# A change to a kernel

A Trainium2 kernel in Tile for eight cores. Each change is traced through the code before it is run; then its result is given, and at the end why.

## The inputs

From the reference program:

~~~python
D_MODEL = 2048
BATCH = 1
SEQ = 256
DEPTH = 2
N_MIXERS = 2
N_LAYERS_A = (DEPTH + 1) // 2
N_LAYERS_B = DEPTH // 2
CHUNK = 128
SGU_WIDTH = D_MODEL
SGU_GROUP = 128
SGU_HEADS = SGU_WIDTH // SGU_GROUP
SSM_WIDTH = D_MODEL
SSM_GROUP = 16
SSM_HEADS = SSM_WIDTH // SSM_GROUP
SSM_STATE = 64
DT_MIN = 1e-3
DT_MAX = 1e-1
FFN_HIDDEN = 5632
CONV_WIDTH = 3
EPS = 1e-6
kernel_name = 'hybrid_sgu_s5_convffn'
_first_inputs = setup_float32
~~~

The reference program's inputs, by name, type and shape, before any split over the cores:

~~~text
x: bfloat16 [1, 256, 2048]
norm_mix_g: bfloat16 [2, 2048]
norm_ffn_g: bfloat16 [2, 2048]
a_w_in: bfloat16 [1, 2048, 4096]
a_g_v: bfloat16 [1, 2048]
a_w_s: bfloat16 [1, 16, 128, 128]
a_b_s: bfloat16 [1, 16, 128]
a_w_out: bfloat16 [1, 2048, 2048]
b_w_in: bfloat16 [1, 2048, 2048]
b_a_re: bfloat16 [1, 128, 64]
b_a_im: bfloat16 [1, 128, 64]
b_log_dt: bfloat16 [1, 128]
b_b_re: bfloat16 [1, 128, 64, 16]
b_b_im: bfloat16 [1, 128, 64, 16]
b_c_re: bfloat16 [1, 128, 16, 64]
b_c_im: bfloat16 [1, 128, 16, 64]
b_d: bfloat16 [1, 2048]
b_w_glu: bfloat16 [1, 2048, 4096]
f_w_up: bfloat16 [2, 2048, 11264]
f_conv_w: bfloat16 [2, 3, 11264]
f_conv_b: bfloat16 [2, 11264]
f_w_down: bfloat16 [2, 5632, 2048]
final_g: bfloat16 [2048]
~~~

## The kernel

This version passes the check below. Parts that the changes do not touch are left out, as marked.

~~~python
import math
from concourse import mybir
import concourse.bass as bass
from concourse.masks import make_identity
BF = mybir.dt.bfloat16
F16 = mybir.dt.float16
F32 = mybir.dt.float32
I32 = mybir.dt.int32
ALU = mybir.AluOpType
ACTF = mybir.ActivationFunctionType
AX = mybir.AxisListType
ET = mybir.EngineType
G8 = [list(range(8))]
EPS = 1e-6
ALLAX = ("core_a", "core_b", "hbm")
HID = 704
FH = 5632
SQD = math.sqrt(2048.0)
TINY = 1e-30
US_TOP = 32768.0
def input_shard_spec():
    return {
# ... lines 23 to 37 left out
def kernel(tc, ins, outs):
    nc = tc.nc
    out = outs[0]
    V, S, P, T = nc.vector, nc.scalar, nc.gpsimd, nc.tensor
# ... lines 42 to 46 left out
    ):
        def psm(shape, dt=F32, name="pm"):
            return pm.tile(shape, dt, name=name, tag="pm")
        def psd(shape, dt=F32, name="pd"):
            return pd.tile(shape, dt, name=name, tag="pd")
        def const(shape, dt, name):
            return cp.tile(shape, dt, name=name)
        def work(shape, dt, name, tag=None, bufs=2):
            return kp.tile(shape, dt, name=name, tag=tag or name, bufs=bufs)
        pid = nc.sync.partition_id()
        bufN = [const([128, 8, 2, 130], F16, f"bufN{h}") for h in range(4)]
        bufH = [[const([128, 8, 2, 128], BF, f"bufH{h}{s}") for s in range(3)] for h in range(2)]
        NST = 8
# ... lines 60 to 88 left out
        wA = const([128, 16, 768], BF, "wA")
# ... lines 90 to 92 left out
        dn = const([128, 8, 6, 256], BF, "dn")
        def carver(flat):
            at = [0]
            def carve(shape, dt):
                n = math.prod(shape) * (2 if dt in (F32, I32) else 1)
                a = flat[:, at[0]:at[0] + n]
                at[0] += n
                assert at[0] <= flat.shape[1], at
                if dt != BF:
                    a = a.bitcast(dt)
                if len(shape) == 1:
                    return a
                names = "abcde"[:len(shape)]
                return a.rearrange(f"p ({' '.join(names)}) -> p {' '.join(names)}", **dict(zip(names, shape)))
# ... lines 107 to 110 left out
        def wload(dst, src, depth=4):
            i = nc.sync.dma_start(dst, src)
            if len(pend) >= depth:
                tc.add_manual_dep(i.ins, pend[-depth].ins.name, mybir.DependencyInfo(mybir.DependencyClass.Sync, mybir.DependencyReason.DATA), reason="paced weights")
            pend.append(i)
        kpc = lambda a: a.rearrange("(k p) c -> p k c", p=128)
        def load_up(l, depth, part=slice(0, 4)):
            wu = ins["f_w_up"]
            for dst, c0, n in ((up0[:, :, 0:256], 0, 256), (up0[:, :, 256:512], FH, 256), (upg, 256, 448), (upv, FH + 256, 448))[part]:
                ks = 4 if n == 256 else 2
                for k0 in range(0, 16, ks):
                    wload(dst[:, k0:k0 + ks, :], kpc(wu[l, 128 * k0:128 * (k0 + ks), bass.ds(pid * HID + c0, n)]), depth)
        def load_dn(l, depth):
            wd = ins["f_w_down"][l].rearrange("(r q) c -> q r c", r=8)
            for i in range(6):
                n = 128 if i < 5 else 64
                for r in range(0, 8, 4):
                    wload(dn[0:n, r:r + 4, i, :], wd[128 * i:128 * i + n, r:r + 4], depth)
# ... lines 129 to 131 left out
        for i, nm in enumerate(("norm_mix_g", "norm_ffn_g")):
# ... lines 133 to 151 left out
        P.dma_start(a3[:, 0, :], ins["b_a_re"][0].rearrange("(q e) p -> q (e p)", e=2))
        P.dma_start(a3[:, 1, :], ins["b_a_im"][0].rearrange("(q e) p -> q (e p)", e=2))
        P.dma_start(ldt[:], ins["b_log_dt"][0].rearrange("(q e) -> q e", e=2))
        P.dma_start(gr[6:8, :], ins["b_d"][0, :].rearrange("(k p) -> k p", p=128))
        xsh = in_upv([2, 256], BF)
        nc.sync.dma_start(xsh, xin[0, :, bass.ds(pid * 256, 256)].rearrange("(h p) c -> p h c", p=128))
        braw = in_dn([2, 8, 16], BF)
        craw = in_dn([2, 2, 64], BF)
        gfo = const([128, 256], BF, "gfo")
        cwr = in_dn([768], BF)[0:16]
        fcw, fcb = ins["f_conv_w"], ins["f_conv_b"]
        for i, (nm, l) in enumerate((("norm_ffn_g", 0), ("norm_mix_g", 1), ("norm_ffn_g", 1))):
            nc.sync.dma_start(gr[2 * i:2 * i + 2, :], ins[nm][l, bass.ds(pid * 256, 256)].rearrange("(k p) -> k p", p=128))
        nc.sync.dma_start(cwr[0:12, 0:704], fcw[:].rearrange("l v (g c) -> (l v g) c", g=2)[:, bass.ds(pid * HID, 704)])
        nc.sync.dma_start(cwr[12:16, 0:704], fcb[:].rearrange("l (g c) -> (l g) c", g=2)[:, bass.ds(pid * HID, 704)])
        for ri, nm in enumerate(("re", "im")):
            nc.sync.dma_start(braw[:, ri], ins["b_b_" + nm][0].rearrange("(q e) p c -> (e p) q c", e=2))
            nc.sync.dma_start(craw[:, ri], ins["b_c_" + nm][0].rearrange("(t g) c p -> (g c) t p", t=2))
        nc.sync.dma_start(gfo[:], ins["final_g"][bass.ds(pid * 256, 256)].partition_broadcast(128))
        for k0 in range(0, 16, 4):
            wload(wA[:, k0:k0 + 4, 512:768], kpc(ins["a_w_out"][0, 128 * k0:128 * k0 + 512, :]), 3)
        load_up(0, 3, slice(0, 3))
        with (
            tc.collective(replica_groups=G8, shared_outs=[b[:] for b in shared], sems=48) as cc,
            tc.manual_schedule(engines={ET.PE, ET.DVE, ET.Activation, ET.Pool}),
        ):
            nsem = [0]
            def allgather(dst, src, pat):
                sem = cc.sems[nsem[0]]
                nsem[0] += 1
                inc = cc.remote_dma_broadcast_einops(dst, src, remote_sem=sem, repeat=pat)
                cc.wait_inc(sem, inc, acquire=[dst])
            nst = [0]
            def gather_stat(st):
                g = gst[nst[0] % NST]
                nst[0] += 1
                allgather(g[:], st, "R p f -> S p R f")
                return g[:].rearrange("p r f -> p (r f)")
            def rsq(src, name):
                r = work([128, 1], F32, name)
                P.tensor_tensor(r[:], src, mhalf[:], op=ALU.pow)
                return r
            def bcast_cols(r, scale, pool=psd):
                dg = work([128, 128], F32, "dg", tag="m5", bufs=6)
                V.tensor_scalar(dg[:], idf[:], r, scale, op0=ALU.mult, op1=ALU.mult)
                ps = pool([128, 128], name="rb")
                T.matmul(ps[:], onf[:], dg[:], start=True, stop=True)
                return ps
            def warm(n):
                ps = psm([128, 4, 128], name="warm")
                for _ in range(n):
                    T.matmul(ps[:], idb[:], idb[:].unsqueeze(1).to_broadcast([128, 4, 128]), start=True, stop=True)
            xT, xsc = [], []
            xss = [work([128, 2], F32, "xss") for h in range(2)]
            def x_r(h, s1):
                r = rsq(s1, "xrr")
                dgb = work([128, 128], BF, "xdg")
                V.tensor_scalar(dgb[:], idb[:], r[:], None, op0=ALU.mult)
                r16 = work([128, 1], BF, "xr16")
                V.tensor_copy(r16[:], r[:])
                return r, r16, dgb
            def x_sc(r, r16):
                rc = work([128, 1], F32, "xrc")
                V.reciprocal(rc[:], r16[:])
                V.tensor_scalar(rc[:], rc[:], r[:], gmx[:, 0:1], op0=ALU.mult, op1=ALU.mult)
                xsc.append(rc)
            def x_turn(h, dgb):
                t = plain(bufH[h][0]).bitcast(F16).rearrange("p (k t) -> p k t", k=16)
                for q in range(4):
                    ps = psd([128, 4, 128])
                    for i in range(4):
                        k = 4 * q + i
                        T.matmul(ps[:, i, :], xr[h][:, 128 * k:128 * k + 128], dgb[:], start=True, stop=True)
                    for i in range(1):
                        S.activation(t[:, 4 * q + i, :], ps[:, i, :], ACTF.Copy, scale=g16[:, 4 * q + i:4 * q + i + 1])
                    V.tensor_tensor(t[:, 4 * q + 1:4 * q + 4, :], ps[:, 1:4, :], g16[:, 4 * q + 1:4 * q + 4].unsqueeze(2).to_broadcast([128, 3, 128]), op=ALU.mult)
                xT.append(t)
            j1 = plain(bufH[0][1])
            S.activation(j1[:, 0:1024], xr[0][:, 0:1024], ACTF.Square, scale=1.0 / SQD, accum_out=xss[0][:, 0:1])
            j2 = plain(bufH[0][2])
            V.scalar_tensor_tensor(j2[:, 0:1024], xr[0][:, 1024:2048], 1.0 / 2048, xr[0][:, 1024:2048], op0=ALU.mult, op1=ALU.mult, accum_out=xss[0][:, 1:2])
            s1 = work([128, 1], F32, "xs1")
            V.scalar_tensor_tensor(s1[:], xss[0][:, 0:1], EPS, xss[0][:, 1:2], op0=ALU.add, op1=ALU.add)
            S.activation(j1, xr[1], ACTF.Square, scale=1.0 / SQD, accum_out=xss[1][:, 0:1])
            ga64 = const([64, 1], F32, "ga64")
            V.tensor_reduce(ga64[:], gr4[:], op=ALU.max, axis=AX.X, apply_absolute_value=True)
            ps = psm([1, 64])
            T.transpose(ps[:], ga64[:], idf[0:64, 0:64])
            ps16 = psm([128, 16], BF)
            T.transpose(ps16[:], gr4[0:16, :], idb[0:16, 0:16])
            gm1 = const([1, 4], F32, "gm1")
            V.tensor_reduce(gm1[:], ps[:].rearrange("p (g k) -> p g k", k=16), op=ALU.max, axis=AX.X)
            V.tensor_scalar(gm1[:], gm1[:], TINY, None, op0=ALU.max)
            ps = psm([128, 4])
            T.matmul(ps[:], onf[0:1, :], gm1[:], start=True, stop=True)
            x0 = x_r(0, s1[:])
            s1 = work([128, 1], F32, "xs1")
            V.tensor_scalar(s1[:], xss[1][:, 0:1], EPS, None, op0=ALU.add)
            gmx = const([128, 8], F32, "gmx")
            V.tensor_copy(gmx[:, 0:4].rearrange("p (l n) -> p n l", l=2), ps[:].rearrange("p (n l) -> p n l", n=2))
            V.reciprocal(gmx[:, 4:8], gmx[:, 0:4])
            g16 = const([128, 16], F32, "g16")
            V.tensor_scalar(g16[:], ps16[:], gmx[:, 4:5], None, op0=ALU.mult)
            s5 = {}
            def s5_prep():
                xT5 = const([128, 2, 8, 2, 128], BF, "xT5")
                kk = const([128, 8, 2, 128], BF, "kk")
                in_kk = carver(kk[:].rearrange("p n t c -> p (n t c)"))
                af = in_dn([3, 128], F32)[0:8]
                V.tensor_copy(af[:, 0:2, :], a3[:])
                V.tensor_copy(af[:, 2, :].rearrange("q (e p) -> q e p", e=2), ldt[:].unsqueeze(2).to_broadcast([8, 2, 64]))
                ps = psm([128, 3, 8])
                for i in range(3):
# ... lines 265 to 267 left out
                lr, li = pr3[:, 0, :], pr3[:, 1, :]
                dt = const([128, 8], F32, "dt")
                P.tensor_tensor(dt[:], ebase[:].to_broadcast([128, 8]), pr3[:, 2, :], op=ALU.pow)
                yield "dt"
                NM = 9 + 33
                mi32 = const([128, NM], I32, "mi32")
# ... lines 274 to 277 left out
                MAGIC = 12582912.0
                def frac(dst, src, tmp):
                    V.tensor_scalar(tmp, src, MAGIC, None, op0=ALU.add)
                    V.tensor_scalar(tmp, tmp, -MAGIC, None, op0=ALU.add)
                    V.tensor_tensor(dst, src, tmp, op=ALU.subtract)
                sm = lambda nm: const([128, 8], F32, nm)
                dl, f0, tp8 = sm("dl"), sm("f0"), sm("tp8")
                V.tensor_tensor(dl[:], dt[:], lr, op=ALU.mult)
                V.tensor_tensor(f0[:], dt[:], li, op=ALU.mult)
                yield "c"
                V.tensor_scalar(f0[:], f0[:], 1.0 / (2 * math.pi), None, op0=ALU.mult)
                yield "c"
                frac(f0[:], f0[:], tp8[:])
                yield "c"
                ang = const([128, 2, 8, NM], F32, "ang")
                tmpa = in_dn([2, 8, NM], F32)
                V.tensor_tensor(ang[:, 0], f0[:].unsqueeze(2).to_broadcast([128, 8, NM]), mul[:].unsqueeze(1).to_broadcast([128, 8, NM]), op=ALU.mult)
                yield "c"
                V.tensor_scalar(ang[:, 1], ang[:, 0], 0.25, None, op0=ALU.add)
                yield "c"
                frac(ang[:], ang[:], tmpa)
                yield "c"
                mag = const([128, 8, 9], F32, "mag")
                V.memset(mag[:, :, 0:1], 1.0)
                P.tensor_tensor(mag[:, :, 1], ebase[:].to_broadcast([128, 8]), dl[:], op=ALU.pow)
                for n in (1, 2, 4):
                    V.tensor_tensor(mag[:, :, n + 1:2 * n + 1], mag[:, :, 1:n + 1], mag[:, :, n:n + 1].to_broadcast([128, 8, n]), op=ALU.mult)
                yield "mag"
                S.activation(ang[:], ang[:], ACTF.Sin, scale=6.2831850)
                yield "sin"
                pw = const([128, 2, 8, 9], F32, "pw")
                V.tensor_tensor(pw[:, 0], mag[:], ang[:, 1, :, 0:9], op=ALU.mult)
                V.tensor_tensor(pw[:, 1], mag[:], ang[:, 0, :, 0:9], op=ALU.mult)
                rotc = ang[:, 1, :, 9:NM]
                rneg = const([128, 8, 33], F32, "rneg")
                V.tensor_scalar(rneg[:], ang[:, 0, :, 9:NM], -1.0, None, op0=ALU.mult)
                rsn = (rneg[:], ang[:, 0, :, 9:NM])
                smul = const([128, 2, 8, 17], F32, "smul")
                V.memset(smul[:], 0.0)
                for ri in range(2):
                    V.tensor_copy(smul[:, ri, :, 1:17], mag[:, :, 8:9].to_broadcast([128, 8, 16]))
                yield "pw"
                den, am1, q1, q2, qr, qi = sm("den"), sm("am1"), sm("q1"), sm("q2"), sm("qr"), sm("qi")
                ai_ = pw[:, 1, :, 1]
                V.tensor_tensor(den[:], lr, lr, op=ALU.mult)
                V.tensor_tensor(q1[:], li, li, op=ALU.mult)
                V.tensor_tensor(den[:], den[:], q1[:], op=ALU.add)
                V.reciprocal(den[:], den[:])
                V.tensor_scalar(am1[:], pw[:, 0, :, 1], -1.0, None, op0=ALU.add)
                V.tensor_tensor(q1[:], am1[:], lr, op=ALU.mult)
                V.tensor_tensor(q2[:], ai_, li, op=ALU.mult)
                V.tensor_tensor(q1[:], q1[:], q2[:], op=ALU.add)
                V.tensor_tensor(qr[:], q1[:], den[:], op=ALU.mult)
                V.tensor_tensor(q1[:], ai_, lr, op=ALU.mult)
                V.tensor_tensor(q2[:], am1[:], li, op=ALU.mult)
                V.tensor_tensor(q1[:], q1[:], q2[:], op=ALU.subtract)
                V.tensor_tensor(qi[:], q1[:], den[:], op=ALU.mult)
                yield "q"
                bb = in_kk([2, 8, 16], F32)
                bt = in_kk([2, 8, 16], F32)
                b3 = lambda a: a.unsqueeze(2).to_broadcast([128, 8, 16])
                V.tensor_tensor(bt[:, 0], braw[:, 0], b3(qr[:]), op=ALU.mult)
                V.tensor_tensor(bt[:, 1], braw[:, 1], b3(qi[:]), op=ALU.mult)
                V.tensor_tensor(bb[:, 0], bt[:, 0], bt[:, 1], op=ALU.subtract)
                V.tensor_tensor(bt[:, 0], braw[:, 1], b3(qr[:]), op=ALU.mult)
                V.tensor_tensor(bt[:, 1], braw[:, 0], b3(qi[:]), op=ALU.mult)
                V.tensor_tensor(bb[:, 1], bt[:, 0], bt[:, 1], op=ALU.add)
                yield "bb"
                mhp = const([128, 2], F32, "mhp")
                i4 = idf[:].rearrange("p (q e c) -> p q e c", e=2, c=16)
                for e in range(2):
                    V.tensor_reduce(mhp[:, e:e + 1], i4[:, :, e, :], op=ALU.add, axis=AX.XY)
                mpr = const([128, 4], F32, "mpr")
                V.tensor_reduce(mpr[:], idf[:].rearrange("p (q c) -> p q c", c=32), op=ALU.add, axis=AX.X)
                ce = const([128, 2, 2, 128], BF, "ce")
                ps = psm([128, 4, 128], BF)
                for ri in range(2):
                    for t in range(2):
                        cpad = work([128, 2, 64], BF, "cpad")
                        V.tensor_tensor(cpad[:], craw[:, ri, t, :].unsqueeze(1).to_broadcast([128, 2, 64]), mhp[:].unsqueeze(2).to_broadcast([128, 2, 64]), op=ALU.mult)
                        T.transpose(ps[:, 2 * ri + t, :], cpad[:].rearrange("p a b -> p (a b)"), idb[:])
                V.tensor_copy(ce[:].rearrange("p a b c -> p (a b) c"), ps[:])
                cu = in_kk([2, 8, 16], F32)
                ce5 = ce[:].rearrange("p r t (q e c) -> p r (t q) e c", e=2, c=16)
                for e in range(2):
                    for ri in range(2):
                        V.tensor_copy(cu[64 * e:64 * e + 64, ri], ce5[64 * e:64 * e + 64, ri, :, e, :])
                cen = const([128, 2, 128], BF, "cen")
                V.tensor_scalar(cen[:], ce[:, 1], -1.0, None, op0=ALU.mult)
                mhn = const([128, 2], F32, "mhn")
                V.tensor_scalar(mhn[:], mhp[:], -1.0, None, op0=ALU.mult)
                xe = const([128, 2, 8, 8, 32], BF, "xe")
                ye = const([128, 2, 8, 8, 32], BF, "ye")
                tab = xT5[:].rearrange("p r n t c -> p (r n t c)").bitcast(F32).rearrange("p (a n q c) -> p a n q c", a=2, n=8, q=8)
                def power_apply(dst, src, p0, neg):
                    bt4 = lambda a: a.unsqueeze(1).to_broadcast([128, 8, 8, 16])
                    pt4 = lambda ri: pw[:, ri, :, p0:p0 + 8].rearrange("p q n -> p n q").unsqueeze(3).to_broadcast([128, 8, 8, 16])
                    for ri in range(2):
                        ta, tb = tab[:, 0], tab[:, 1]
                        V.tensor_tensor(ta, bt4(src[:, 0]), pt4(ri), op=ALU.mult)
                        yield "p"
                        P.tensor_tensor(tb, bt4(src[:, 1]), pt4(1 - ri), op=ALU.mult)
                        yield "p"
                        P.tensor_tensor(ta, ta, tb, op=ALU.add if ri else ALU.subtract)
                        for e in range(2):
                            S.activation(dst[:, ri, :, :, 16 * e:16 * e + 16], ta, ACTF.Copy, scale=(mhn if neg and ri else mhp)[:, e:e + 1])
                        yield "p"
                s5.update(zip(("rotc", "rsn", "smul", "xT5", "kk", "ye"), (rotc, rsn, smul, xT5, kk, ye)))
                yield "ce"
                yield from power_apply(xe, bb, 0, False)
                yield from power_apply(ye, cu, 1, True)
                for ri in range(2):
                    for n in range(0, 8, 2):
                        ps = psm([128, 4, 128], BF)
                        for a in range(4):
                            T.transpose(ps[:, a, :], xe[:, ri, n + a // 2, 4 * (a % 2):4 * (a % 2) + 4, :].rearrange("p q c -> p (q c)"), idb[:])
                        S.copy(xT5[:, ri, n:n + 2].rearrange("p n t c -> p (n t) c"), ps[:])
                        yield "x"
                for n in range(0, 8, 2):
                    ps = psm([128, 4, 128])
                    for a in range(4):
                        t = a % 2
                        xs = lambda ri: xe[:, ri, n + a // 2, 4 * t:4 * t + 4, :].rearrange("p q c -> p (q c)")
                        T.matmul(ps[:, a, :], xs(0), ce[:, 0, t, :], start=True, stop=False)
                        T.matmul(ps[:, a, :], xs(1), cen[:, t, :], start=False, stop=True)
                    V.tensor_tensor(kk[:, n:n + 2].rearrange("p n t (q c) -> p (n t) q c", c=32), ps[:].rearrange("p a (q c) -> p a q c", c=32),
                                    mpr[:].unsqueeze(1).unsqueeze(3).to_broadcast([128, 4, 4, 32]), op=ALU.mult)
                    yield "k"
            prep = s5_prep()
            def step(n=1):
                for _ in range(n):
                    next(prep, None)
            def step_to(label):
                while next(prep, label) != label:
                    pass
            vt, ut, uvst = [], [], []
            sts = [work([128, 2], F32, "uvst") for h in range(2)]
            def uv_mm(h, c0):
                ps = psm([128, 256], name="psuv")
                for k in range(16):
                    T.matmul(ps[:], xT[h][:, k, :], wA[:, k, c0:c0 + 256], start=k == 0, stop=k == 15)
                return ps
            def u_part(h):
                ps = uv_mm(h, 0)
                u = in_dn([256], F32)
                S.activation(u[:], ps[:], ACTF.Gelu_apprx_tanh, scale=xsc[h][:])
                ut.append(u)
            def u_max(h):
                um = work([128, 1], F32, "um")
                V.tensor_reduce(um[:], ut[h][:], op=ALU.max, axis=AX.X, apply_absolute_value=True)
                V.tensor_scalar(sts[h][:, 1:2], um[:], sbd[:], TINY, op0=ALU.mult, op1=ALU.max)
            def v_part(h):
                v = in_dn([257], F32)
                P.memset(v[:, 256:257], math.sqrt(256 * EPS))
                ps = uv_mm(h, 256)
                S.activation(v[:, 0:256], ps[:], ACTF.Gelu_apprx_tanh, scale=xsc[h][:])
                vj = plain(bufH[1][1 + h]).bitcast(F32)[:, 0:257]
                S.activation(vj, v[:], ACTF.Square, scale=1.0 / SQD, accum_out=sts[h][:, 0:1])
                vt.append(v[:, 0:256])
            def uv_stat(h):
                allgather(gst2[h][:], sts[h][:], "R p f -> S p R f")
            finv = {}
            def spatial(h):
                rv = rsq(reduce1(nc, work, gst2[h][:, :, 0], ALU.add, "vs1"), "rv")
                bd = reduce1(nc, work, gst2[h][:, :, 1], ALU.max, "bd")
                f = work([128, 1], F32, "f")
                V.reciprocal(f[:], bd)
                vr = work([128, 256], F16, "vr", tag="m5", bufs=6)
                V.tensor_scalar(vr[:], vt[h], rv[:], None, op0=ALU.mult)
                V.tensor_scalar(ut[h][:], ut[h][:], f[:], US_TOP, op0=ALU.mult, op1=ALU.mult)
                ps = psm([128, 256], name="pss")
                for i in range(2):
                    T.matmul(ps[:, 128 * i:128 * i + 128], wsT[:, i, :], vr[:, 128 * i:128 * i + 128], start=True, stop=True)
                sg = work([128, 256], F32, "sg", tag="t1k", bufs=5)
                V.tensor_tensor(sg[:], ps[:], gvb[:], op=ALU.mult)
                us = work([128, 256], F16, "us", tag="m5", bufs=6)
                for i in range(2):
                    sl = slice(128 * i, 128 * i + 128)
                    V.scalar_tensor_tensor(us[:, sl], sg[:, sl], bsT[:, i:i + 1], ut[h][:, sl], op0=ALU.add, op1=ALU.mult)
                ps = psm([128, 2, 128], F16, name="pst")
                for i in range(2):
                    T.transpose(ps[:, i, :], us[:, 128 * i:128 * i + 128], idh[:])
                um = work([128, 2, 128], F16, "usm", tag="m5", bufs=6)
                S.copy(um[:], ps[:])
                allgather(usb[h], um[:], "R p m t -> S p R m t")
                ps = bcast_cols(bd, 1.0 / US_TOP)
                fi = in_dn([128], F32)
                S.copy(fi[:], ps[:])
                finv[h] = fi
            x_turn(0, x0[2])
            ps = psm([128, 2], BF)
            T.transpose(ps[:], bsr[:], idb[0:2, 0:2])
            bsT = const([128, 2], F32, "bsT")
            V.tensor_copy(bsT[:], ps[:])
            x1 = x_r(1, s1[:])
            x_sc(*x0[0:2])
            gvm = const([128, 2], F32, "gvm")
            V.tensor_reduce(gvm[:], gvb[:].rearrange("p (h d) -> p h d", h=2), op=ALU.max, axis=AX.X, apply_absolute_value=True)
            wl1 = const([128, 2], F32, "wl1")
            V.tensor_reduce(wl1[:], wsr[:], op=ALU.add, axis=AX.X, apply_absolute_value=True)
            V.scalar_tensor_tensor(wl1[:], wl1[:], 46.0, gvm[:], op0=ALU.mult, op1=ALU.mult)
            bab = const([128, 2], F32, "bab")
            V.tensor_reduce(bab[:], bsT[:].unsqueeze(2), op=ALU.max, axis=AX.X, apply_absolute_value=True)
            V.tensor_tensor(wl1[:], wl1[:], bab[:], op=ALU.add)
            sbd = const([128, 1], F32, "sbd")
            V.tensor_reduce(sbd[:], wl1[:], op=ALU.max, axis=AX.X)
            u_part(0)
            x_turn(1, x1[2])
            x_sc(*x1[0:2])
            v_part(0)
            u_max(0)
            uv_stat(0)
            wsT = const([128, 2, 128], BF, "wsT")
            ps = psm([128, 2, 128], BF)
            for i in range(2):
                T.transpose(ps[:, i, :], wsr[:, i, :], idb[:])
            V.tensor_copy(wsT[:], ps[:])
            P.affine_select(out=wsT[:], in_=wsT[:], pattern=[[0, 2], [1, 128]], compare_op=ALU.is_ge, fill=0.0, base=0, channel_multiplier=-1)
            u_part(1)
            step_to("dt")
            v_part(1)
            u_max(1)
            uv_stat(1)
            for h in range(2):
                ps = psm([128, 2, 128], BF)
                for m in range(2):
                    T.transpose(ps[:, m, :], xsh[:, h, 128 * m:128 * m + 128], idb[:])
                V.tensor_copy(hres[:, h], ps[:])
            load_up(0, 3, slice(3, 4))
            warm(4)
            spatial(0)
            step(2)
            warm(4)
            spatial(1)
            step_to("mag")
            ps = psm([128, 8], BF)
            T.transpose(ps[:], gr[:], idb[0:8, 0:8])
            gT = const([128, 8], F32, "gT")
            V.tensor_copy(gT[:], ps[:])
            for i in range(3):
                V.tensor_scalar(gT[:, 2 * i:2 * i + 2], gT[:, 2 * i:2 * i + 2], gmx[:, 5 + i:6 + i], None, op0=ALU.mult)
            stt, ghs, sqs, rr = {}, {}, {}, {}
            def pub_sq(h, gi):
                sq = work([128, 2, 128], F32, "sq", tag="t1k", bufs=5)
                S.activation(sq[:], hres[:, h], ACTF.Square)
                gh = work([128, 2, 128], F32, "gh")
                for m in range(2):
                    S.activation(gh[:, m, :], hres[:, h, m, :], ACTF.Copy, scale=gT[:, 2 * gi + m:2 * gi + m + 1])
                sqs[h], ghs[h] = sq, gh
            def pub_st(h):
                ps = psd([128, 1], name="pst")
                for m in range(2):
                    T.matmul(ps[:], sqs[h][:, m, :], onf[:, 0:1], start=m == 0, stop=m == 1)
                st = work([128, 1], F32, "hst")
                V.tensor_scalar(st[:], ps[:], 1.0 / 2048, EPS / 8, op0=ALU.mult, op1=ALU.add)
                stt[h] = gather_stat(st[:])
            def pub_r(h):
                rr[h] = rsq(reduce1(nc, work, stt[h], ALU.add, "hs1"), "hr")
            def pub_msg(h, dst):
                rb = bcast_cols(rr[h][:], 1.0)
                if h == 1:
                    V.tensor_copy(nmsg[1][:, :, 0:2], nmsg[0][:, :, 128:130])
                V.tensor_tensor(nmsg[h][:, :, 2:130], ghs[h][:], rb[:].unsqueeze(1).to_broadcast([128, 2, 128]), op=ALU.mult)
                allgather(dst[:], nmsg[h][:], "R p m t -> S p R m t")
            flat = lambda b: b[:].rearrange("p r m t -> p (r m) t")
            def a_out(h):
                ps = psm([128, 2, 128])
                w = usb[h].rearrange("p r m t -> p (r m) t")
                for m in range(2):
                    for k in range(16):
                        T.matmul(ps[:, m, :], wA[:, k, 512 + 128 * m:640 + 128 * m], w[:, k, :], start=k == 0, stop=k == 15)
                tmp = work([128, 2, 128], F32, "tmp", tag="t1k", bufs=5)
                V.tensor_tensor(tmp[:], ps[:], finv[h].unsqueeze(1).to_broadcast([128, 2, 128]), op=ALU.mult)
                V.tensor_tensor(hres[:, h], hres[:, h], tmp[:], op=ALU.add)
            unfinished = []
            def up_flush():
                while unfinished:
                    unfinished.pop()()
            pups = {}
            def up_mm(l, h, i):
                hn = flat(bufN[h] if l == 0 else bufN[2 + h])
                if i < 5:
                    if i < 2:
                        wg, wv = up0[:, :, 128 * i:128 * i + 128], up0[:, :, 256 + 128 * i:384 + 128 * i]
                    else:
                        wg, wv = upg[:, :, 128 * i - 256:128 * i - 128], upv[:, :, 128 * i - 256:128 * i - 128]
                    ps = psm([128, 2, 130], name="pup")
                    for a, w in enumerate((wg, wv)):
                        for k in range(16):
                            T.matmul(ps[:, a, :], w[:, k, :], hn[:, k, :], start=k == 0, stop=k == 15)
                    zs = [(ps[:, a, :], cw[:, i, l, a, :]) for a in range(2)]
                else:
                    ps = psm([128, 130], name="pup")
                    for k in range(16):
                        T.matmul(ps[0:64, :], upg[:, k, 384:448], hn[:, k, :], start=k == 0, stop=k == 15)
                        T.matmul(ps[64:128, :], upv[:, k, 384:448], hn[:, k, :], start=k == 0, stop=k == 15)
                    zs = [(ps[:], cmx[:, l, :])]
                pups[h] = zs
            def up_post(l, h, i):
                zs = pups[h]
                accs = [work([128, 128], F32, "acc", bufs=6) for _ in zs]
                for acc, (z, c) in zip(accs, zs):
                    S.activation(acc[:], z[:, 2:130], ACTF.Identity, scale=c[:, 2:3], bias=c[:, 3:4])
                for k in (1, 0):
                    for acc, (z, c) in zip(accs, zs):
                        V.scalar_tensor_tensor(acc[:], z[:, k:k + 128], c[:, k:k + 1], acc[:], op0=ALU.mult, op1=ALU.add)
                th = work([128, 128], F32, "th", bufs=3)
                n = 128 if i < 5 else 64
                gate, tv = accs[0][0:n, :], th[0:n, :]
                S.activation(tv, gate, ACTF.Tanh, scale=0.5)
                up_flush()
                def finish():
                    if i < 5:
                        val = accs[1][:]
                    else:
                        vl = work([64, 128], F32, "vl")
                        V.tensor_copy(vl[:], accs[0][64:128, :])
                        val = vl[:]
                    V.scalar_tensor_tensor(tv, tv, 1.0, gate, op0=ALU.add, op1=ALU.mult)
                    V.tensor_tensor(hm[h][i // 2][0:n, i % 2, :], tv, val, op=ALU.mult)
                    if i % 2:
                        allgather(bufH[h][i // 2][:], hm[h][i // 2][:], "R p m t -> S p R m t")
                unfinished.append(finish)
                if i == 5:
                    up_flush()
            dps = {}
            def dn_T(h, s):
                if s == 0:
                    dps[h] = [psd([128, 128], name=f"pd{m}") for m in range(2)]
                for m in range(2):
                    for r in range(8):
                        for i in range(2):
                            T.matmul(dps[h][m][:], dn[:, r, 2 * s + i, 128 * m:128 * m + 128], bufH[h][s][:, r, i, :],
                                     start=s == 0 and r == 0 and i == 0, stop=s == 2 and r == 7 and i == 1)
            def dn_resid(h):
                for m in range(2):
                    V.tensor_tensor(hres[:, h, m, :], hres[:, h, m, :], dps[h][m][:], op=ALU.add)
            def dn_tok(h, s):
                if s == 0:
                    dps[h] = psd([128, 256], name="pdt")
                for r in range(8):
                    for i in range(2):
                        T.matmul(dps[h][:], bufH[h][s][:, r, i, :], dn[:, r, 2 * s + i, :],
                                 start=s == 0 and r == 0 and i == 0, stop=s == 2 and r == 7 and i == 1)
            def dn_tok_resid(h):
                V.tensor_tensor(htok[:, h, 0:256], htok[:, h, 0:256], dps[h][:], op=ALU.add)
            def s5_u(h):
                ps = psm([128, 2, 128])
                hT = flat(s5["src"][h])[:, :, 2:130]
                for t in range(2):
                    for k in range(16):
                        T.matmul(ps[:, t, :], wA[:, k, 128 * t:128 * t + 128], hT[:, k, :], start=k == 0, stop=k == 15)
                ub = work([128, 2, 16, 8], BF, "ub", tag="m5", bufs=6)
                S.activation(ub[:].rearrange("p t k j -> p t (k j)"), ps[:], ACTF.Copy, scale=gmx[:, 2:3])
                u32 = work([128, 2, 128], F32, "u32")
                S.activation(u32[:], ps[:], ACTF.Copy, scale=gmx[:, 2:3])
                s5[h] = (u32, ub)
# ... lines 635 to 666 left out
            def s5_rot(h):
                u32, yp, t1, t2 = s5[h]
                gg = s5["g"]
                hb = work([128, 2, 8, 16], BF, "hb", tag="m5", bufs=6)
                c0 = 16 * h
                for ri in range(2):
                    V.tensor_tensor(t1[:, ri], gg[:, ri, :, 0:16], s5["rotc"][:, :, c0:c0 + 16], op=ALU.mult)
                    V.tensor_tensor(t2[:, ri], gg[:, ri, :, 0:16], s5["rsn"][ri][:, :, c0:c0 + 16], op=ALU.mult)
                for ri in range(2):
                    V.tensor_tensor(hb[:, ri], t1[:, ri], t2[:, 1 - ri], op=ALU.subtract)
                s5[h] = (u32, yp, hb)
            def s5_out(h):
                u32, yp, hb = s5[h]
                for t in range(2):
                    for j in range(8):
                        for ri in range(2):
                            for q in range(4):
                                T.matmul(yp[t][32 * q:32 * q + 32, :, j], s5["ye"][:, ri, j, 4 * t + q, :], hb[:, ri, 4 * t + q, :], start=False, stop=j == 7 and ri == 1)
                y = work([128, 2, 128], F32, "y", tag="t1k", bufs=5)
                for t in range(2):
                    V.scalar_tensor_tensor(y[:, t, :], u32[:, t, :], gT[:, 6 + t:7 + t], yp[t][:].rearrange("p k j -> p (k j)"), op0=ALU.mult, op1=ALU.add)
                gy = work([128, 2, 128], BF, "gy", tag="m5", bufs=6)
                S.activation(gy[:], y[:], ACTF.Gelu_apprx_tanh)
                allgather(gyb[h], gy[:], "R p m t -> S p R m t")
            def glu(h):
                yT = gyb[h].rearrange("p r m t -> p (r m) t")
                pg = [psm([128, 2, 128], name=f"pg{gv}") for gv in range(2)]
                for gv in (1, 0):
                    for m in range(2):
                        for k in range(16):
                            c = 256 + 256 * gv + 128 * m
                            T.matmul(pg[gv][:, m, :], wA[:, k, c:c + 128], yT[:, k, :], start=k == 0, stop=k == 15)
                s5["pg", h] = pg
            def glu_post(h):
                pg = s5["pg", h]
                th = work([128, 2, 128], F32, "gth", tag="t1k", bufs=5)
                S.activation(th[:], pg[1][:], ACTF.Tanh, scale=0.5)
                fm = lambda a: a.rearrange("p m t -> p (m t)")
                V.scalar_tensor_tensor(fm(th[:]), fm(th[:]), 1.0, fm(pg[0][:]), op0=ALU.add, op1=ALU.mult)
                V.scalar_tensor_tensor(fm(hres[:, h]), fm(th[:]), 0.5, fm(hres[:, h]), op0=ALU.mult, op1=ALU.add)
            def to_tok(h):
                ps = psd([128, 2, 128], name="ptk")
                for m in range(2):
                    T.transpose(ps[:, m, :], hres[:, h, m, :], idf[:])
                S.copy(htok[:, h, 0:256], ps[:].rearrange("p m t -> p (m t)"))
            def final_a(h):
                msg = work([128, 256], BF, "fmsg", tag="m5", bufs=6)
                V.tensor_tensor(msg[:], htok[:, h, 0:256], gfo[:], op=ALU.mult)
                st = work([128, 1], F32, "fst")
                fj = plain(bufH[0][0]).bitcast(F32)[:, 0:257]
                S.activation(fj, htok[:, h, :], ACTF.Square, scale=1.0 / SQD, accum_out=st[:])
                stt[h] = gather_stat(st[:])
                allgather(bufF[h], msg[:], "R p f -> S p R f")
            def final_b(h):
                r = rsq(reduce1(nc, work, stt[h], ALU.add, "fs1"), "fr")
                ot = s5["xT5"][:, h].rearrange("p n t c -> p (n t c)")
                hff = bufF[h].rearrange("p r f -> p (r f)")
                for q in range(2):
                    sl = slice(1024 * q, 1024 * q + 1024)
                    V.tensor_scalar(ot[:, sl], hff[:, sl], r[:], None, op0=ALU.mult)
                    nc.sync.dma_start(out[0, 128 * h:128 * h + 128, sl], ot[:, sl])
            a_out(0)
            pub_sq(0, 0)
            a_out(1)
            pub_st(0)
            pub_sq(1, 0)
            step_to("sin")
            warm(4)
            pub_st(1)
            pub_r(0)
            step_to("pw")
            warm(6)
            pub_msg(0, bufN[0])
            pub_r(1)
            warm(3)
            pub_msg(1, bufN[1])
            V.tensor_copy(cwr[:, 704:768], cwr[:, 640:704])
            ps = psm([128, 6, 16], BF)
            for i in range(6):
                T.transpose(ps[:, i, :], cwr[:, 128 * i:128 * i + 128], idb[0:16, 0:16])
            cw = const([128, 6, 2, 2, 4], F32, "cw")
            for l in range(2):
                V.tensor_copy(cw[:, :, l, :, 0:3], ps[:, :, 6 * l:6 * l + 6].rearrange("p i (v g) -> p i g v", g=2))
            V.tensor_copy(cw[:, :, :, :, 3], ps[:, :, 12:16].rearrange("p i (l g) -> p i l g", g=2))
            V.tensor_scalar(cw[:, :, :, 1, :], cw[:, :, :, 1, :], 0.5, None, op0=ALU.mult)
            for l in range(2):
                V.tensor_scalar(cw[:, :, l, :, 0:3], cw[:, :, l, :, 0:3], gmx[:, 2 * l + 1:2 * l + 2], None, op0=ALU.mult)
            cmx = const([128, 2, 4], F32, "cmx")
            for g in range(2):
                V.tensor_copy(cmx[64 * g:64 * g + 64], cw[64 * g:64 * g + 64, 5, :, g, :])
            step_to("q")
            warm(8)
            def up(l, h, i):
                up_mm(l, h, i)
                up_post(l, h, i)
            for i in range(6):
                up(0, 0, i)
                if i == 1:
                    step_to("bb")
                if i == 3:
                    step_to("ce")
            P.memset(dn[64:128, :, 5, :], 0.0)
            load_dn(0, 3)
            wload(wA[:, :, 0:256], kpc(ins["b_w_in"][0]), 2)
            for gv in range(2):
                wload(wA[:, :, 256 + 256 * gv:512 + 256 * gv], kpc(ins["b_w_glu"][0, :, bass.ds(pid * 256 + 2048 * gv, 256)]), 2)
            for i in range(2):
                up(0, 1, i)
                step(1)
            for s in range(3):
                dn_T(0, s)
                step(2)
            dn_resid(0)
            pub_sq(0, 1)
            up_mm(0, 1, 2)
            pub_st(0)
            up_post(0, 1, 2)
            up_mm(0, 1, 3)
            pub_r(0)
            up_post(0, 1, 3)
            up_mm(0, 1, 4)
            pub_msg(0, bufN[2])
            up_post(0, 1, 4)
            up(0, 1, 5)
            step(40)
            load_up(1, 2)
            s5["src"] = [bufN[2], bufN[3]]
            dn_T(1, 0)
            s5_u(0)
            s5_states(0)
# ... lines 797 to 799 left out
            dn_resid(1)
            load_dn(1, 2)
            pub_sq(1, 1)
            s5_out(0)
            pub_st(1)
            warm(8)
            pub_r(1)
            pub_msg(1, bufN[3])
# ... lines 808 to 815 left out
            to_tok(0)
            warm(4)
            pub_msg(0, bufN[2])
            s5_out(1)
            warm(6)
            up(1, 0, 0)
            up(1, 0, 1)
# ... lines 823 to 848 left out
            final_b(1)
def reduce1(nc, work, src, op, name):
    t = work([128, 1], mybir.dt.float32, name)
    nc.vector.tensor_reduce(t[:], src, op=op, axis=mybir.AxisListType.X)
    return t[:]
~~~

## The check

Each version is built for the chip and then run in the instruction-level simulator with its race detector on. The run must end, and the outputs must be finite and agree with the reference within bounds. A version can fail by a data race, a semaphore race, a deadlock, NaN or inf, wrong values, a read of memory that it has not written, or a refusal by the build. The simulator fills memory that was never written with NaN and refuses most reads of bytes that still belong to an earlier tile. Tile gives a tile its slot at its first write; tiles of one tag take their slots in the order in which the code first writes them, while other ready work may be reordered; a deadlock over slots is found when the kernel is built. The race detector takes semaphore waits and drains, with what follows from them, as order. Queue order serves between TensorE's matmuls and transposes, except in the row-tile case below; on another engine it does not order a compute instruction's write after an earlier compute instruction's read, whatever the distance. It also counts as data races, when nothing orders them, two engines on one PSUM bank and 32-partition quadrant, reads included; two matmuls from different row tiles of one tiling mode into one bank and quadrant; and two Pool instructions in which different Q7 cores both read or both write the same 16 partitions, the cores being counted from each operand's start partition. A wait on an engine's compute instruction covers its earlier compute instructions. Most reads of SBUF or PSUM bytes last written under another tensor's name are refused, padding included.

## Change 1, to the kernel above

~~~diff
--- before.py
+++ after.py
@@ -205,7 +205,7 @@
             xss = [work([128, 2], F32, "xss") for h in range(2)]
             def x_r(h, s1):
                 r = rsq(s1, "xrr")
-                dgb = work([128, 128], BF, "xdg")
+                dgb = work([128, 128], BF, "xdg", tag="m5", bufs=6)
                 V.tensor_scalar(dgb[:], idb[:], r[:], None, op0=ALU.mult)
                 r16 = work([128, 1], BF, "xr16")
                 V.tensor_copy(r16[:], r[:])
@@ -308,6 +308,8 @@
                 pw = const([128, 2, 8, 9], F32, "pw")
                 V.tensor_tensor(pw[:, 0], mag[:], ang[:, 1, :, 0:9], op=ALU.mult)
                 V.tensor_tensor(pw[:, 1], mag[:], ang[:, 0, :, 0:9], op=ALU.mult)
+                pw16 = const([128, 2, 9, 8], F16, "pw16")
+                V.tensor_copy(pw16[:].rearrange("p r n q -> p r q n"), pw[:])
                 rotc = ang[:, 1, :, 9:NM]
                 rneg = const([128, 8, 33], F32, "rneg")
                 V.tensor_scalar(rneg[:], ang[:, 0, :, 9:NM], -1.0, None, op0=ALU.mult)
@@ -342,6 +344,18 @@
                 V.tensor_tensor(bt[:, 0], braw[:, 1], b3(qr[:]), op=ALU.mult)
                 V.tensor_tensor(bt[:, 1], braw[:, 0], b3(qi[:]), op=ALU.mult)
                 V.tensor_tensor(bb[:, 1], bt[:, 0], bt[:, 1], op=ALU.add)
+                def normed(a, mh, nm):
+                    mx = const([128, 1], F32, nm + "nrm")
+                    V.tensor_reduce(mx[:], a.rearrange("p r q c -> p (r q c)"), op=ALU.max, axis=AX.X, apply_absolute_value=True)
+                    V.tensor_scalar(mx[:], mx[:], TINY, None, op0=ALU.max)
+                    ri_ = const([128, 1], F32, nm + "nrr")
+                    V.reciprocal(ri_[:], mx[:])
+                    a16 = in_kk([2, 16, 8], F16)
+                    V.tensor_scalar(a16.rearrange("p r c q -> p r q c"), a, ri_[:], None, op0=ALU.mult)
+                    m2 = const([128, 2, 2], F32, nm + "nm2")
+                    V.tensor_scalar(m2[:, 0], mh, mx[:], None, op0=ALU.mult)
+                    V.tensor_scalar(m2[:, 1], mh, mx[:], -1.0, op0=ALU.mult, op1=ALU.mult)
+                    return a16, m2
                 yield "bb"
                 mhp = const([128, 2], F32, "mhp")
                 i4 = idf[:].rearrange("p (q e c) -> p q e c", e=2, c=16)
@@ -364,28 +378,29 @@
                         V.tensor_copy(cu[64 * e:64 * e + 64, ri], ce5[64 * e:64 * e + 64, ri, :, e, :])
                 cen = const([128, 2, 128], BF, "cen")
                 V.tensor_scalar(cen[:], ce[:, 1], -1.0, None, op0=ALU.mult)
-                mhn = const([128, 2], F32, "mhn")
-                V.tensor_scalar(mhn[:], mhp[:], -1.0, None, op0=ALU.mult)
+                b16 = normed(bb, mhp[:], "b")
+                c16 = normed(cu, mhp[:], "c")
                 xe = const([128, 2, 8, 8, 32], BF, "xe")
                 ye = const([128, 2, 8, 8, 32], BF, "ye")
-                tab = xT5[:].rearrange("p r n t c -> p (r n t c)").bitcast(F32).rearrange("p (a n q c) -> p a n q c", a=2, n=8, q=8)
+                tab = xT5[:].rearrange("p r n t c -> p (r n t c)").bitcast(F16).rearrange("p (r a n c q) -> p r a n c q", r=2, a=2, n=8, q=8)
                 def power_apply(dst, src, p0, neg):
-                    bt4 = lambda a: a.unsqueeze(1).to_broadcast([128, 8, 8, 16])
-                    pt4 = lambda ri: pw[:, ri, :, p0:p0 + 8].rearrange("p q n -> p n q").unsqueeze(3).to_broadcast([128, 8, 8, 16])
+                    a16, m2 = src
+                    bt4 = lambda a: a.unsqueeze(1).to_broadcast([128, 8, 16, 8])
+                    pt4 = lambda ri: pw16[:, ri, p0:p0 + 8, :].unsqueeze(2).to_broadcast([128, 8, 16, 8])
                     for ri in range(2):
-                        ta, tb = tab[:, 0], tab[:, 1]
-                        V.tensor_tensor(ta, bt4(src[:, 0]), pt4(ri), op=ALU.mult)
+                        ta, tb = tab[:, ri, 0], tab[:, ri, 1]
+                        V.tensor_tensor(ta, bt4(a16[:, 0]), pt4(ri), op=ALU.mult)
                         yield "p"
-                        P.tensor_tensor(tb, bt4(src[:, 1]), pt4(1 - ri), op=ALU.mult)
+                        V.tensor_tensor(tb, bt4(a16[:, 1]), pt4(1 - ri), op=ALU.mult)
                         yield "p"
-                        P.tensor_tensor(ta, ta, tb, op=ALU.add if ri else ALU.subtract)
+                        V.tensor_tensor(ta, ta, tb, op=ALU.add if ri else ALU.subtract)
                         for e in range(2):
-                            S.activation(dst[:, ri, :, :, 16 * e:16 * e + 16], ta, ACTF.Copy, scale=(mhn if neg and ri else mhp)[:, e:e + 1])
+                            S.activation(dst[:, ri, :, :, 16 * e:16 * e + 16], ta.rearrange("p n c q -> p n q c"), ACTF.Copy, scale=m2[:, int(neg and ri), e:e + 1])
                         yield "p"
                 s5.update(zip(("rotc", "rsn", "smul", "xT5", "kk", "ye"), (rotc, rsn, smul, xT5, kk, ye)))
                 yield "ce"
-                yield from power_apply(xe, bb, 0, False)
-                yield from power_apply(ye, cu, 1, True)
+                yield from power_apply(xe, b16, 0, False)
+                yield from power_apply(ye, c16, 1, True)
                 for ri in range(2):
                     for n in range(0, 8, 2):
                         ps = psm([128, 4, 128], BF)
@@ -484,6 +499,7 @@
             u_part(0)
             x_turn(1, x1[2])
             x_sc(*x1[0:2])
+            step_to("dt")
             v_part(0)
             u_max(0)
             uv_stat(0)
@@ -494,22 +510,22 @@
             V.tensor_copy(wsT[:], ps[:])
             P.affine_select(out=wsT[:], in_=wsT[:], pattern=[[0, 2], [1, 128]], compare_op=ALU.is_ge, fill=0.0, base=0, channel_multiplier=-1)
             u_part(1)
-            step_to("dt")
             v_part(1)
+            step_to("mag")
             u_max(1)
             uv_stat(1)
+            step_to("sin")
+            warm(2)
+            spatial(0)
             for h in range(2):
                 ps = psm([128, 2, 128], BF)
                 for m in range(2):
                     T.transpose(ps[:, m, :], xsh[:, h, 128 * m:128 * m + 128], idb[:])
                 V.tensor_copy(hres[:, h], ps[:])
             load_up(0, 3, slice(3, 4))
-            warm(4)
-            spatial(0)
-            step(2)
+            step_to("pw")
             warm(4)
             spatial(1)
-            step_to("mag")
             ps = psm([128, 8], BF)
             T.transpose(ps[:], gr[:], idb[0:8, 0:8])
             gT = const([128, 8], F32, "gT")
@@ -725,16 +741,16 @@
                     sl = slice(1024 * q, 1024 * q + 1024)
                     V.tensor_scalar(ot[:, sl], hff[:, sl], r[:], None, op0=ALU.mult)
                     nc.sync.dma_start(out[0, 128 * h:128 * h + 128, sl], ot[:, sl])
+            step_to("q")
             a_out(0)
             pub_sq(0, 0)
             a_out(1)
             pub_st(0)
             pub_sq(1, 0)
-            step_to("sin")
             warm(4)
             pub_st(1)
+            step_to("bb")
             pub_r(0)
-            step_to("pw")
             warm(6)
             pub_msg(0, bufN[0])
             pub_r(1)
@@ -754,28 +770,24 @@
             cmx = const([128, 2, 4], F32, "cmx")
             for g in range(2):
                 V.tensor_copy(cmx[64 * g:64 * g + 64], cw[64 * g:64 * g + 64, 5, :, g, :])
-            step_to("q")
-            warm(8)
+            step_to("ce")
+            P.memset(dn[64:128, :, 5, :], 0.0)
+            load_dn(0, 3)
+            wload(wA[:, :, 0:256], kpc(ins["b_w_in"][0]), 2)
+            for gv in range(2):
+                wload(wA[:, :, 256 + 256 * gv:512 + 256 * gv], kpc(ins["b_w_glu"][0, :, bass.ds(pid * 256 + 2048 * gv, 256)]), 2)
+            warm(6)
             def up(l, h, i):
                 up_mm(l, h, i)
                 up_post(l, h, i)
             for i in range(6):
                 up(0, 0, i)
-                if i == 1:
-                    step_to("bb")
-                if i == 3:
-                    step_to("ce")
-            P.memset(dn[64:128, :, 5, :], 0.0)
-            load_dn(0, 3)
-            wload(wA[:, :, 0:256], kpc(ins["b_w_in"][0]), 2)
-            for gv in range(2):
-                wload(wA[:, :, 256 + 256 * gv:512 + 256 * gv], kpc(ins["b_w_glu"][0, :, bass.ds(pid * 256 + 2048 * gv, 256)]), 2)
+                step(2)
             for i in range(2):
                 up(0, 1, i)
-                step(1)
             for s in range(3):
                 dn_T(0, s)
-                step(2)
+                step(3)
             dn_resid(0)
             pub_sq(0, 1)
             up_mm(0, 1, 2)
~~~

### Trace

1. The diff, hunk by hunk.
 - `x_r`: `xdg` moves from its own tag (2 slots) to tag `m5`, `bufs=6`.
 - `s5_prep`: new const `pw16`, F16 [128, 2, 9, 8], copied from `pw`.
 - `s5_prep`: new helper `normed`, with consts `nrm`, `nrr`, `nm2` and an F16 block carved from `kk`.
 - `s5_prep`: `mhn` goes; `tab` becomes F16 with an extra `r` axis; `power_apply` takes `(a16, m2)`, and two Pool operations become Vector ones.
 - Schedule: `step_to("dt")` moves before `v_part(0)`; "mag", "sin" and "pw" come earlier; `spatial(0)` goes before the `hres` transposes and the fourth up-weight load.
 - Schedule: "q" comes before `a_out(0)`, "bb" before `pub_r(0)`, "ce" before the up loop. The `dn` memset and the `dn`/`wA` loads move ahead of `up(0, 0, i)`. Step counts change.

2. Tag `m5`. `xdg` is [128, 128] bf16, 256 bytes; `dg` in that tag is 512 bytes, so the slot size does not grow. First writes: `xdg` 0 in slot 0, `xdg` 1 in slot 1, then `vr`, `us`, `usm`, `dg` of h=0 in slots 2 to 5. `vr` of h=1 wants slot 0, whose readers are the matmuls of `x_turn(0)`; `us` of h=1 wants slot 1, read last in `x_turn(1)`. Both turns precede `spatial` in the code. `usm` and `dg` of h=1 take slots 2 and 3, last read by the matmuls and transposes of `spatial(0)`. Nothing waits on a later instruction.

3. SBUF space. Freed: two `xdg` slots, 512 bytes, and `mhn`, 32 after padding. Added: `pw16`, 2·9·8·2 = 288; four [128, 1] consts, 128; two `nm2`, 64. That is 480 against 544, so there is no growth.

4. Does the carve of `kk` overflow? `kk` has 8·2·128 = 2048 elements. `bb`, `bt` and `cu` take 2·8·16·2 = 512 each, 1536 together. Each `a16` is 2·16·8 = 256 at two bytes; two make 512. The total is 2048, and `assert at[0] <= flat.shape[1]` admits equality. The omitted lines 265–267 and 274–277 sit after `in_kk` is made; no printed line carves more.

5. `normed` shapes. `a` is [128, 2, 8, 16], contiguous, so flattening `(r q c)` is legal, and the max goes to F32. The scaled write uses `a16.rearrange("p r c q -> p r q c")`, matching `a` in r, q, c. `V.tensor_scalar(m2[:, 1], mh, mx[:], -1.0, ...)` mixes a per-partition fp32 operand with an immediate, which the engine takes. `mx` is at least TINY before the reciprocal, so no division by zero arises. `mhp` is written before either call, and `cu` is filled for both e halves before `normed(cu, ...)`.

6. Do the new indices compute the old tables? `pw16` receives `pw` through "p r n q -> p r q n", shape [128, 2, 8, 9] on both sides. In `power_apply`, `bt4(a16[:, 0])` is (n broadcast, c, q), and `pt4` is (n, c broadcast, q) from rows `p0:p0 + 8`: rows 0..7 for `xe`, 1..8 for `ye`. All nine are written. `tab` needs 2·2·8·16·8 = 4096 elements, exactly `xT5`'s 2·8·2·128. ScalarE reads `ta` as (n, q, c) into `dst[:, ri, :, :, 16e:16e+16]`, 8 by 8 by 16. The operands need at most three free dimensions.

7. Sign and scale. For ri=0 the result is a0·p0 − a1·p1; for ri=1, a0·p1 + a1·p0, as before. `int(neg and ri)` is 0 for `xe` always, 0 for `ye` with ri=0 and 1 for `ye` with ri=1, where the factor is −mh·mx. The norm removed is restored by `m2`. Could F16 overflow or lose too much? `a16` is at most 1 in size, and for decaying modes the powers are at most 1, so sums stay within 2. Each F16 rounding is finer than the final bf16 rounding of `xe` and `ye`. No printed line adds a low-precision reduction.

8. Lifetime of `b16` and `c16` inside `kk`. The "k" steps overwrite `kk` after both `power_apply` runs finish reading. `tab` in `xT5` likewise: the `S.copy` writes of "x" come after the last ScalarE read of `ta`. These orders fall under the dependency tracking of the same tiles. Moving Pool work to Vector removes Pool accesses and adds none to PSUM. All new Vector inputs start at partition 0, so the quadrant condition in the Trainium skill's VectorE page is not met.

9. Generator labels. The order of yields is dt, six c, mag, sin, pw, q, bb, ce. The new calls ask for dt, mag, sin, pw, q, bb, ce, each once, with no `step(n)` between. None asks for a label already passed, so nothing runs to exhaustion early. After "ce" there remain 6 + 6 + 8 + 4 = 24 yields. The up loop takes 12, ending `ye`; `dn_T` takes 9, through eight "x" and one "k"; `step(40)` takes the rest before `s5_states`.

10. PSUM slots under the moved steps. The "x" and "k" steps allocate from tag `pm` and evacuate within the step. `dps[0]` holds `pd` tiles during `dn_T`, a different tag. `up` finishes `up_post`'s PSUM reads before `step(2)`; the deferred `finish` reads only SBUF. No slot is held across a step that needs it released later.

11. `dn` overlays. `af` is now carved before `v` of h=0, so offsets shift, but the carved sum is unchanged. The early `load_dn(0, 3)` must follow every read of `af`, `tmpa`, `braw`, `craw`, `cwr`, `ut`, `vt` and `finv`. `finv` is last read in `a_out(1)`, `cwr` at the `cw` transposes, `braw` before "bb" and `craw` before "ce"; all precede the load. Might the Pool memset of `dn[64:128, :, 5, :]` meet the Pool memset of a `v` column with different Q7 cores? ScalarE reads `v` after the first memset, and Pool's `rsq` in `spatial`, ahead of the second memset, takes a sum built from that read, so a semaphore chain separates them.

12. `wA` and `upv`. Columns 0:512 are last read by `uv_mm(1, 256)`, columns 512:768 by `a_out(1)`; both stand before the moved loads. `xsh` is carved from `upv`, and `load_up(0, 3, slice(3, 4))` still follows its transposes. `pend` keeps backward-only dependencies, so no cycle appears.

13. Collectives. The broadcasts stay in the order stat 0, stat 1, `usb[0]`, `usb[1]`, then the `pub` stats and messages, so their semaphore indices from `nsem` stay as before. `spatial(0)` still follows `v_part(1)`, the last reader of `xT[1]`.

14. Weighing. No certain fault appears. The riskiest new accesses are the exact-fit `kk` carve, closed by 1536 + 512 = 2048, and the earlier `dn` overwrite, closed by `step_to("ce")` and the `cw` transposes standing before it. The remaining risk lies in the omitted carve lines and the F16 bounds. The forecast is a pass.

Verdict before the run: it passes the check (chance of passing: 82 in 100).

### Result

The version passed the check.

## Why change 1 passed

A near version deadlocked:

~~~text
concourse.bass_interp.DeadlockException: Deadlock detected!
Tile cmx_787 (needed by I-788, InstTensorReduce from kernel.py::349) is waiting for a slot of tag 'cmx' (without tag= or offset=, a tile's tag is its name) of pool 'const' (bufs=1); all of that tag's slots are held by cmx_749.
Tile pup_1013 (needed by I-1014, InstMatmult from kernel.py::583) is waiting for a slot of tag 'pm' of pool 'pmm' (bufs=4); all of that tag's slots are held by pup_821, pup_866, pup_915, pup_966.
If the tiles on a line above must be live at the same time, raise bufs= for their tag or give some of them another tag.
[cut]
~~~

From that version to this one:

~~~diff
--- before.py
+++ after.py
@@ -346,12 +346,12 @@
                 V.tensor_tensor(bb[:, 1], bt[:, 0], bt[:, 1], op=ALU.add)
                 def normed(a, mh, nm):
-                    mx = const([128, 1], F32, nm + "mx")
+                    mx = const([128, 1], F32, nm + "nrm")
                     V.tensor_reduce(mx[:], a.rearrange("p r q c -> p (r q c)"), op=ALU.max, axis=AX.X, apply_absolute_value=True)
                     V.tensor_scalar(mx[:], mx[:], TINY, None, op0=ALU.max)
-                    ri_ = const([128, 1], F32, nm + "mxr")
+                    ri_ = const([128, 1], F32, nm + "nrr")
                     V.reciprocal(ri_[:], mx[:])
                     a16 = in_kk([2, 16, 8], F16)
                     V.tensor_scalar(a16.rearrange("p r c q -> p r q c"), a, ri_[:], None, op0=ALU.mult)
-                    m2 = const([128, 2, 2], F32, nm + "m2")
+                    m2 = const([128, 2, 2], F32, nm + "nm2")
                     V.tensor_scalar(m2[:, 0], mh, mx[:], None, op0=ALU.mult)
                     V.tensor_scalar(m2[:, 1], mh, mx[:], -1.0, op0=ALU.mult, op1=ALU.mult)
~~~

The fragile place is the naming in `normed`. `const` passes only `name=name`, and the message states that without `tag=` a tile's tag is its name, in pool 'const' with bufs=1. Two tiles of one name therefore share a single slot.

The near version built `nm + "mx"`. The call `normed(cu, mhp[:], "c")` made it `cmx`, the name of the convolution table `cmx = const([128, 2, 4], F32, "cmx")`. That table is written before `step_to("ce")`, so it took the slot (cmx_749). The `V.tensor_reduce` in `normed` then waited for it (cmx_787, I-788). The table is still read by `up_post`, through `zs = [(ps[:], cmx[:, l, :])]`, each time i == 5, after the reduce in code order.

The second message line likely follows: with Vector held at the reduce, `up_post` cannot finish reading its `pup` tiles. Four stay held, the fifth, pup_1013, has no slot, and i == 5 is never reached, so the reads that must end before `cmx` is freed do not run.

Here the suffixes "nrm", "nrr" and "nm2" give `cnrm`, `cnrr`, `cnm2` and their "b" twins. No other printed const has these names, so each has its own slot. The rule comes from the message and from `const`. The `kk` carve also fits exactly: 1536 + 512 = 2048.

On a chip. No chip run of this version is shown, and a pass in the simulator leaves that open.

The trace in hindsight. The forecast was right. No traced step on slots, order or sizes is false. Steps 4, 6 and 9 carry the sound part: recounted, the carve is 2048 elements, `tab` is 4096, and 24 yields remain after "ce". The omission is that step 3 counts the new consts' bytes and step 5 their shapes, but no step compares their composed names with existing names, the one place where the near version broke. Steps 4 and 14 left the unprinted carve lines open; the build passing settles the assert on `kk`. Step 7 assumed decaying modes for the F16 bounds, and its sentence that each F16 rounding is finer than the final bf16 rounding is too broad, since it does not hold where the two products nearly cancel; the passing result settles accuracy for the test's inputs only.

To carry over. When a change adds tiles whose names are composed from a prefix in a pool with bufs=1 and tag defaulting to the name, expand each name and compare it with every other tile there. A match with a tile still read later can deadlock the build.
